# A change to a kernel

A Trainium2 kernel in raw Bass. Each change is traced through the code before it is run; then its result is given, and at the end why.

## The inputs

From the reference program:

~~~python
D_MODEL = 1024
BATCH = 1
SEQ = 256
DEPTH = 2
N_MIXERS = 2
MLA_HEADS = 8
MLA_Q_RANK = 384
MLA_KV_RANK = 256
MLA_NOPE_DIM = 128
MLA_ROPE_DIM = 64
MLA_V_DIM = 128
ROPE_THETA = 10000.0
MOBA_HEADS = 8
MOBA_HEAD_DIM = D_MODEL // MOBA_HEADS
MOBA_BLOCK = 256
MOBA_TOP_K = 3
REL_BUCKETS = 32
REL_MAX_DISTANCE = 1024
D_FF = 4 * D_MODEL
Q_BLOCK = 128
RMS_EPS = 1e-6
N_MLA_LAYERS = (DEPTH + 1) // 2
N_MOBA_LAYERS = DEPTH // 2
DEPTH_2 = 1
GRID_W = 64
CTX_LEN = 256
EPS = 1e-6
NA_HEADS = 8
HEAD_DIM = 64
NA_WIDTH = NA_HEADS * HEAD_DIM
NA_ROWS = 8
NA_COLS = 16
SSD_HEADS = 8
SSD_HEAD_DIM = 64
SSD_WIDTH = SSD_HEADS * SSD_HEAD_DIM
SSD_GROUPS = 2
SSD_STATE = 128
SSD_CONV = 3
SSD_CHUNK = 128
GN = SSD_GROUPS * SSD_STATE
XBC_WIDTH = SSD_WIDTH + 2 * GN
MIX_WIDTH = NA_WIDTH + SSD_WIDTH
IN_WIDTH = 3 * NA_WIDTH + SSD_WIDTH + XBC_WIDTH + 2 * SSD_HEADS
D_FF_2 = 2816
FFN_CONV = 3
_drawn_inputs = setup_inputs
def setup_inputs(seed=0):
    out = dict(first_inputs(seed))
    for name, value in second_inputs(seed + 1).items():
        if name != "x":
            out[name + "_2"] = value
    return out
def setup_inputs(seed=0):
    import zlib
    import numpy as np
    out = dict(_drawn_inputs(seed))
    spreads = {}
    factors = {'mla_q_a_norm': 5.154,
     'mla_kv_a_norm': 3.461,
     'mla_q_nope_norm': 5.835,
     'mla_q_rope_norm': 8.0,
     'mla_k_nope_norm': 7.248,
     'mla_k_rope_norm': 8.0,
     'moba_q_norm': 8.0,
     'moba_k_norm': 8.0,
     'ctx_2': 5.284,
     'ada_b_2': 4.563,
     'norm1_w_2': 3.671,
     'rpb_2': 8.0,
     'ssd_conv_b_2': 57.518,
     'a_log_2': 3.469,
     'ssd_d_2': 64.0,
     'ssd_norm_w_2': 5.502,
     'norm2_w_2': 3.37,
     'ffn_conv_b_2': 35.345}
    for name, (base, spread) in spreads.items():
        noise = np.random.default_rng([zlib.crc32(name.encode()), seed]).standard_normal(out[name].shape)
        drawn = base * np.exp(spread * noise) if base else spread * noise
        out[name] = __import__('jax').numpy.asarray(drawn.astype(out[name].dtype))
    for name, factor in factors.items():
        out[name] = (out[name] * factor).astype(out[name].dtype)
    return out
~~~

## The kernel

This version passes the check below. Parts that the changes do not touch are left out, as marked.

~~~python
import math
from contextlib import ExitStack
import numpy as np
import concourse.bass as bass
from concourse import mybir
F32 = mybir.dt.float32
F32R = mybir.dt.float32r
I32 = mybir.dt.int32
ALU = mybir.AluOpType
ACT = mybir.ActivationFunctionType
AX = mybir.AxisListType
P = 128
T = 256
D = 1024
KD = D // P
EPS = 1e-6
H = 8
QR, KVR, NOPE, ROPE, VD = 384, 256, 128, 64, 128
FF = 4096
BUCKETS = 32
NA = 512
# ... lines 22 to 33 left out
def starts(sizes):
    at, out = 0, {}
    for name, n in sizes.items():
        out[name] = at
        at += n
    out[None] = at
    return out
# ... lines 41 to 48 stand in the diff
        seq += [(0, s + 1)] if s + 1 < steps else []
        seq.append((1, s))
    return seq
SMALL = [("t5a", 6), ("h0", 4), ("t5b", 18), ("cT", 3), ("kpe", 1), ("qn", 4), ("kn", 4), ("qp", 2), ("att0", 24), ("m0", 4), ("d0", 4),
         ("h1", 4), ("q1", 4), ("k1", 4), ("att1", 24), ("m1", 4), ("d1", 4), ("hx", 4), ("dtrow", 1),
         ("cum", 1), ("cumcol", 1), ("later", 1), ("xsrow", 5), ("state", 2), ("cb", 2),
         ("nq", 2), ("nk", 2), ("na", 32), ("seg", 8), ("yoff", 4), ("yT", 2), ("m2", 4), ("d2", 4)]
def plan():
    small, at = {}, 0
    for name, n in SMALL:
        small[name] = at
        at += n
    chunk, unit, down = 0, 0, 0
    first_chunk, first_unit, released = {}, {}, []
    for name, n, units, group in GEMMS:
# ... lines 64 to 82 left out
        unit += units
        if name == "mlp0":
            first_unit["ada0"] = unit
            unit += 3
# ... lines 87 to 93 stand in the diff
MLPS = {"mlp0": "d0", "mlp1": "d1"}
GC, GU, RELEASED, SU = plan()
ROOTS = [(0, 2), (2, 8), (8, 40), (40, 56), (0, 2), (0, 2), (8, 40), (0, 2), (0, 2), (0, 2), (0, 2), (0, 2), (0, 2)]
HI0 = dict(h0=0, cT=4, m0=7, h1=11, m1=15, hc=19, hx=23, yT=27, m2=29)
# ... lines 98 to 103 stand in the diff
        seq.append(("P", h))
        if h + 3 < H:
            seq.append(("S", h + 3))
        seq.append(("O", h))
# ... lines 108 to 123 left out
def spread(ap, at, n):
    dims = [list(x) for x in ap.ap]
    dims.insert(1 + at, [0, n])
    return bass.AP(ap.tensor, ap.offset, dims)
def program(nc, weights, x_in, ctx_in, cols_in, rows_in, consts_in, select_in, pos_col_in, t5_pos_in, t5_cols_in, rpb_in, gates_dram,
            final_dram, t5_dram, out):
    with ExitStack() as stack:
# ... lines 131 to 137 left out
        x = sbuf("x", [P, 2, D])
        work = sbuf("work", [P, 6144])
        bias = sbuf("bias", [P, 4096])
        gates = sbuf("gates", [P, 2, D])
# ... lines 142 to 145 left out
        stat = sbuf("stat", [P, 384])
# ... lines 147 to 173 left out
        xn = view(work, 4096, 2, D)
# ... lines 175 to 192 left out
        nv = view(arena, 2048, 2, NA)
        ncv = view(arena, 3072, 2, NA)
# ... lines 195 to 219 left out
        def t5_rows(b):
            at = 8576 if b % 2 else 0
            return arena[0:32, at:at + T5N]
        CTX0 = 1
        def ctx_term(n, kk):
            at = (12288 if n % 2 else 2048) + 512 * kk
            return arena[:, at:at + 512]
        def act_pair(which, k, a, n):
            return tuple(acts[:, which, p, k * T + a:k * T + a + n] for p in range(2))
# ... lines 229 to 235 left out
        gemm_ready, down_used = sem("gemm_ready"), sem("chunk_used")
# ... lines 237 to 239 left out
        act_hi, act_lo = sem("activation_hi_ready"), sem("activation_lo_ready")
# ... lines 241 to 249 left out
        x_normed = [sem(f"x_normed{t}") for t in range(2)]
# ... lines 251 to 258 left out
        means_ready, roots_ready = sem("means_ready"), sem("roots_ready")
# ... lines 260 to 266 left out
        def gbank(u):
            return ps[u % 4]
        def sbank(u):
            return ps[4 + u % 4]
        def gemm_out(eng, u, i=None):
            eng.wait_ge(gemm_ready, u + 1 if i is None else 4 * i + (u + 1))
        def gemm_gone(eng, u):
            eng.wait_ge(gemm_free[u % 4], u // 4 + 1)
# ... lines 275 to 293 left out
        def released(eng, c, i=None, per=0):
            kind, value = RELEASED[c]
            semaphore = {"gemm": gemm_ready, "down": down_used, "small": small_ready}[kind]
# ... lines 297 to 302 left out
        CHUNKS = GC["glu"] + KF2
        def quarters_of(n):
            return att[:, 2048 + 512 * n:2560 + 512 * n].rearrange("p (a b) -> p a b", a=4)
        def tokens_of(which, part_, k, t):
            return acts[:, which, part_, :].rearrange("p (k n) -> p k n", n=T)[:, k:k + 4, t * P:(t + 1) * P]
        block = stack.enter_context(nc.Block())
        @block.sync
        def _(sp):
            sp.dma_start(x[:, :, :], x_in).then_inc(x_in_sb, 16)
            def load(name, j, i=None, pitch=0):
                c = GC[name] + j
                w, at = weights[name], j
                if c >= 2:
                    sp.wait_ge(lo_ready, c - 1 if i is None else pitch * i + (c - 1))
                src = w[at] if i is None else w[pitch * i + at]
# ... lines 318 to 337 left out
            for j in range(3):
                load("mlp1", j)
            sp.wait_ge(gemm_ready, GU["mlp1"])
            sp.dma_start(ctx, ctx_in).then_inc(ctx_in_sb, 16)
# ... lines 342 to 348 stand in the diff
            small_out(sp, SU["nk"] + 1)
            sp.dma_start(select, select_in).then_inc(select_in_sb, 16)
            load("out", 2)
            load("out", 3)
            load("glu", 0)
            load("glu", 1)
            sp.wait_ge(gemm_ready, GU["out"])
# ... lines 356 to 364 left out
            load("glu", 2)
            load_down(1)
            load("glu", 3)
            with sp.Fori(0, 4) as i:
                for step in range(2, 6):
                    load_down(step, i)
                    load("glu", step + 2, i, 4)
            load_down(18)
            load("glu", 20)
            load_down(19)
            load("glu", 21)
            load_down(20)
            load_down(21)
            for t in range(2):
                sp.wait_ge(out_ready, t + 1)
                sp.dma_start(out[:, t, :], xn[:, t, :]).then_inc(stored, 16)
            sp.wait_ge(stored, 32)
        @block.gpsimd
        def _(pool):
            pool.memset(half[:, :], -0.5).then_inc(pool_step, 1)
            pool.wait_ge(pool_step, 1)
            def roots(first, last):
                for n in range(first, last):
                    a, b = ROOTS[n]
                    pool.wait_ge(means_ready, n + 1)
                    pool.tensor_tensor(stat[:, a:b], stat[:, a:b], half[:, 0:b - a], ALU.pow).then_inc(roots_ready, 1)
# ... lines 391 to 393 left out
            roots(0, 5)
            pool.wait_ge(act_lo, LO["m0"])
# ... lines 396 to 421 left out
        def _(pe):
# ... lines 423 to 425 left out
            def gemm_start(u, i=None):
                if u >= 4:
                    pe.wait_ge(gemm_free[u % 4], u // 4 if i is None else i + u // 4)
            def weights_in(c, i=None, pitch=0):
                pe.wait_ge(lo_ready, c + 1 if i is None else pitch * i + (c + 1))
            def slot(c, kts, width):
                return tuple(split[:, c % 2, p, 0:kts * width].rearrange("p (k n) -> p k n", k=kts) for p in range(2))
            def product(out_, a, b, first, last):
                pe.matmul(out_, a[0], b[0], start=first, stop=False)
                pe.matmul(out_, a[0], b[1], start=False, stop=False)
                return pe.matmul(out_, a[1], b[0], start=False, stop=last)
            def flip(u, pieces, large=False):
# ... lines 438 to 441 left out
                ins.then_inc(gemm_ready if large else small_ready, 1)
            def rows_to_cols(name, norm=0):
                for t in range(2):
                    if norm:
                        pe.wait_ge(x_normed[t], norm)
# ... lines 447 to 451 left out
            def rows_units(c, u, kts, width, piece, lhs, group=1, i=None, pitch=0):
                pieces = range(0, width, piece)
                for g in range(group):
                    weights_in(c + g, i, pitch)
                    w = slot(c + g, kts, width)
                    for m, a in enumerate(pieces):
                        for t in range(len(lhs)):
# ... lines 459 to 465 left out
                            if g == group - 1:
                                ins.then_inc(gemm_ready, 1)
                    if g < group - 1:
                        ins.then_inc(down_used, 1)
            def rows_gemm(name, chunks, kts, width, piece, lhs, group=1):
                per = len(lhs) * (width // piece)
                for j in range(0, chunks, group):
                    rows_units(GC[name] + j, GU[name] + per * (j // group), kts, width, piece, lhs, group)
            def rows_of(which, kts=0):
                return [lambda k, t=t: act_pair(which, kts + k, t * P, P) for t in range(2)]
            def cols_unit(c, u, feats, which, i=None, pitch=0, start_=True):
# ... lines 477 to 482 left out
                ins.then_inc(gemm_ready, 1)
            def mlp(name, steps, tiles, turns, after=None):
# ... lines 485 to 489 left out
                def down(n, s, i=None):
                    weights_in(c0 + n, i, 8)
                    pe.wait_ge(act_lo, LO0[name] + s + 1 if i is None else 4 * i + (LO0[name] + s + 1))
# ... lines 493 to 503 left out
                    if i is not None or s < steps - 1:
                        ins.then_inc(down_used, 1)
# ... lines 506 to 545 left out
            pe.wait_ge(act_lo, LO["h0"])
# ... lines 547 to 583 left out
            rows_gemm("mla_o", 4, 4, 512, 512, rows_of(1), 2)
            rows_to_cols("m0", 1)
            pe.wait_ge(act_lo, LO["m0"])
            def modulation(layer, n):
                u = GU[f"ada{layer}"]
                if n == 29:
# ... lines 590 to 592 left out
                    gemm_start(u)
                    m = 0
                    for chunk in ((6, 7, 8, 9) if layer else (0, 1, 2, 3, 12, 13, 14, 15)):
                        for f in range(4):
                            ins = pe.matmul(gbank(u)[:, m:m + 1], part[:, chunk, f * P:(f + 1) * P],
                                            const("ones", 0, 1), start=True, stop=True)
                            m += 1
                    ins.then_inc(gemm_ready, 1)
                    for g, chunk in enumerate((10, 11) if layer else (4, 5)):
                        gemm_start(u + 1 + g)
                        pe.matmul(gbank(u + 1 + g)[:, :], const("ones"), part[:, chunk, :], start=True, stop=True)\
                            .then_inc(gemm_ready, 1)
            mlp("mlp0", 16, 2, 3, lambda n: modulation(0, n))
            rows_to_cols("h1", 2)
            pe.wait_ge(act_lo, LO["h1"])
# ... lines 608 to 621 left out
            causal_attention("att1", scores1, lambda t, h: qkv[:, t, 2 * D + h * P:2 * D + (h + 1) * P], H)
            for h in range(H):
                small_gone(pe, SU["att1"] + unit_c[("O", h)])
            rows_gemm("moba_o", 4, 4, 512, 512, rows_of(1), 2)
            rows_to_cols("m1", 3)
            pe.wait_ge(act_lo, LO["m1"])
            def modulation_and_context(n):
                modulation(1, n)
                if n == 30:
                    pe.wait_ge(normed, 4)
                    for t in range(2):
                        for half in range(2):
# ... lines 634 to 641 stand in the diff
            gemm_start(u)
            w = slot(c, KD, 16)
            for n in range(2):
                for k in range(KD):
                    ins = product(gbank(u)[0:16, T * n:T * n + T], tuple(p[:, k, :] for p in w),
                                  act_pair(n, k, 0, T), k == 0, k == KD - 1)
            ins.then_inc(gemm_ready, 1)
            for j in range(2):
                weights_in(GC["xs"] + j)
                for f in range(2):
                    cols_unit(GC["xs"] + j, GU["xs"] + 2 * j + f, (f, f), (0, 1))
                if j == 0:
                    gemm_gone(pe, GU["dt"])
# ... lines 655 to 659 left out
            weights_in(GC["bc"])
            for f in range(2):
                cols_unit(GC["bc"], GU["bc"] + f, (f, f), (0, 1))
            weights_in(GC["bc"] + 1)
            for f in range(2):
                cols_unit(GC["bc"] + 1, GU["bc"] + 2 + f, (f,), (0,))
            rows_gemm("q", 2, 4, 512, 512, both[:2], 2)
            for j in range(2):
                c, u = GC["k"] + j, GU["k"] + 3 * j
# ... lines 669 to 675 stand in the diff
            small_start(u)
            b = sbank(u)
            pe.matmul(b[0:16, 0:T], dA(0), const("upto"), start=True, stop=False)
# ... lines 679 to 729 left out
            for u in (GU["k"] + 2, GU["k"] + 5):
                gemm_gone(pe, u)
            for u in range(GU["v"], GU["v"] + 4):
                gemm_gone(pe, u)
            for kind, i in seq_w:
# ... lines 735 to 745 left out
                else:
# ... lines 747 to 756 left out
                    if i % 2:
                        ins.then_inc(gemm_ready, 1)
# ... lines 759 to 773 left out
            for h in range(H):
                pe.wait_ge(w_mat, h + 1)
                wm = Wm[:, h % 2, :]
                for t, parts in enumerate(([(0, 0), (384, 0), (512, 1)], [(128, 0), (256, 1), (640, 1)])):
# ... lines 778 to 780 left out
                    if h == H - 1:
                        ins.then_inc(gemm_ready, 1)
# ... lines 783 to 806 left out
            pe.wait_ge(act_lo, LO["m2"])
# ... lines 808 to 811 left out
            def down(s, i=None):
                pe.wait_ge(act_lo, LO0["glu"] + s + 1 if i is None else 4 * i + (LO0["glu"] + s + 1))
                pe.wait_ge(down_lo, s + 1 if i is None else 4 * i + (s + 1))
                at = 2 * (s % 2)
# ... lines 816 to 835 left out
        def _(act):
# ... lines 837 to 842 left out
            def copy(out_, in_, scale=None):
                if scale is None:
                    return act.activation(out_, in_, ACT.Copy)
                return act.activation(out_, in_, ACT.Copy, scale=scale)
            def split_hi(c, i=None, pitch=0):
# ... lines 848 to 850 left out
                copy(split[:, c % 2, 0, 0:n], raw[:, c % 2, 0:n]).then_inc(hi_ready, 1)
            def used(c, i=None, pitch=0):
                per = {"gemm": 4, "down": pitch // 2}.get(RELEASED[c][0], 0)
                released(act, c, i, per)
                if c + 2 < CHUNKS:
                    split_hi(c + 2, i, pitch)
            def empty(u, dst, n=512, scale=None, a=0):
                gemm_out(act, u)
                src = gbank(u)[:, a:a + n]
                copy(dst, src, scale).then_inc(gemm_free[u % 4], 1)
            def small_empty(u, dst, n=512, scale=None):
                small_out(act, u)
                copy(dst, sbank(u)[:, 0:n], scale).then_inc(small_free[u % 4], 1)
# ... lines 864 to 867 left out
            def pair_empty(u, dst, scale=None):
                small_out(act, u)
                copy(dst, halves(u), scale).then_inc(small_free[u % 4], 1)
            def cols_hi(name, which=0):
                for n in range(4):
                    if which:
                        gemm_gone(act, GU[name] + n)
                    else:
                        small_gone(act, SU[name] + n)
                    copy(tokens_of(which, 0, 4 * (n % 2), n // 2), quarters_of(n)).then_inc(act_hi, 1)
            def x_squares(units, ns, small=False, gated=None):
                for n in ns:
                    if gated is None:
                        (small_gone if small else gemm_gone)(act, units + n)
                    else:
                        act.wait_ge(x_added, gated + n + 1)
                    t, a = n % 2, 512 * (n // 2)
                    act.activation(xn[:, t, a:a + 512], x[:, t, a:a + 512], ACT.Square,
                                   accum_out=stat[:, 72 + n:73 + n]).then_inc(x_sq, 1)
            def norm_second_tile(root):
                act.wait_ge(roots_ready, root)
                copy(xn[:, 1, :], x[:, 1, :], stat[:, 1:2]).then_inc(x_normed[1], 1)
# ... lines 890 to 944 left out
            for n, fs in enumerate((2, 2, 1)):
# ... lines 946 to 950 left out
                ins.then_inc(act_hi, 1)
# ... lines 952 to 978 left out
            def causal_attention(name, count):
# ... lines 980 to 991 left out
                def head_out(h):
                    u = SU[name] + unit_c[("O", h)]
                    small_out(act, u)
                    copy(acts[:, 1, 0, h * T:(h + 1) * T], sbank(u)[:, 0:T]).then_inc(out_hi, 1)
# ... lines 996 to 1007 left out
            def all_used(name, n):
                for j in range(n):
                    used(GC[name] + j)
            def square_relu(name, beside=None, peel=0):
                def hidden(s, i=None):
                    u = GU[name] + s
                    act.activation(relu_t[:, s % 2, :], gbank(u)[:, :], ACT.Relu).then_inc(gemm_free[u % 4], 1)
# ... lines 1015 to 1021 left out
                    copy(hi, square_t[:, s % 2, :]).then_inc(hidden_hi, 1)
                mlp(name, 16, 3, hidden, beside, peel)
            project_to_x("mla_o")
            norm_second_tile(5)
            cols_hi("m0")
            used(GC["mla_o"] + 3)
            def ctx_products(n, i=None):
# ... lines 1029 to 1034 left out
                for kk in range(4):
                    k = 4 * (j % 2) + kk
                    ins = copy(ctx_term(j, kk), att[:, 2048 * (j % 2) + 512 * kk:2048 * (j % 2) + 512 * (kk + 1)],
# ... lines 1038 to 1041 left out
            x_squares(SU["d0"], range(4), True)
            norm_second_tile(6)
            cols_hi("h1")
            used(GC["mlp0"] + 31)
            c0, u0 = GC["qkv"], GU["qkv"]
            with act.Fori(0, 2) as i:
                for j in range(4):
                    used(c0 + j, i, 4)
                    for m in range(j - 1, j + 1) if j % 2 else ():
# ... lines 1051 to 1053 left out
                        act.activation(att[:, 512 * (m % 2):512 * (m % 2) + 512], gbank(u)[:, :], ACT.Square)\
                            .then_inc(sq_ready, 1)
                        copy(qkv[:, m % 2, bass.ds(i * 1024 + 512 * (m // 2), 512)], gbank(u)[:, :])\
                            .then_inc(gemm_free[u % 4], 1)
            for j in range(4):
                used(c0 + 8 + j)
                for m in range(j - 1, j + 1) if j % 2 else ():
                    empty(u0 + 8 + m, qkv[:, m % 2, 2048 + 512 * (m // 2):2560 + 512 * (m // 2)])
# ... lines 1062 to 1064 left out
                pair_empty(SU["k1"] + n, pair(k1T, n), col("moba_k"))
            causal_attention("att1", H)
            project_to_x("moba_o")
            norm_second_tile(8)
# ... lines 1069 to 1079 stand in the diff
            def softplus():
                act.wait_ge(sp_abs, 1)
                act.activation(tmp(2), tmp(1), ACT.Exp, scale=-1.0).then_inc(sp_exp, 1)
                act.activation(stat[:, 80:96], row("a_log"), ACT.Exp).then_inc(a_exp, 1)
                act.wait_ge(sp_u, 1)
                act.activation(tmp(4), tmp(3), ACT.Ln).then_inc(sp_ln, 1)
            used(GC["dt"])
            for j in range(4):
                if j == 1:
                    softplus()
                used(GC["xs"] + j)
                for n in (2 * j, 2 * j + 1):
                    u, y, m = conv_units[n]
                    gemm_out(act, u)
                    act.activation(y, gbank(u)[:, 0:m], ACT.Identity, scale=col("conv_w", 3 * n + 1, 1),
                                   bias=col("conv_b", n, 1)).then_inc(conv_mid, 1)
                for n in (2 * j, 2 * j + 1):
                    u, y, m = conv_units[n]
                    gemm_gone(act, u)
                    act.activation(y, y, ACT.Silu).then_inc(conv_act, 1)
            all_used("q", 2)
            for j in range(2):
                used(GC["k"] + j)
                u = GU["k"] + 3 * j + 2
                gemm_out(act, u)
                copy(nkT[:, 2 * j:2 * j + 2, T:2 * T], gbank(u)[:, :].rearrange("p (a b) -> p a b", a=2))\
                    .then_inc(gemm_free[u % 4], 1)
            all_used("z", 2)
            for t in range(2):
# ... lines 1109 to 1117 stand in the diff
            small_out(act, u)
            act.activation(tmp(7), sbank(u)[:, 0:64], ACT.Exp).then_inc(small_free[u % 4], 1)
            for n in range(5):
# ... lines 1121 to 1128 left out
            def pair_out(p):
                gemm_out(act, GU["na_o"] + p)
                copy(acts[:, 1, 0, p * T:(p + 1) * T], gbank(GU["na_o"] + p)[:, 0:T]).then_inc(out_hi, 1)
            for i in range(2 * H + 1):
# ... lines 1133 to 1138 left out
                if i:
# ... lines 1140 to 1142 left out
                    copy(view(att, 2048 + 1024 * (h % 2), 4, T)[:, :, t * P:(t + 1) * P], halves(u, 4, P))\
# ... lines 1144 to 1150 left out
            for n in range(2):
                u = SU["yT"] + n
                small_out(act, u)
                for a in range(2):
                    k = 4 + 2 * n + a
                    ins = copy(acts[:, 1, 0, k * T:(k + 1) * T], sbank(u)[:, T * a:T * (a + 1)],
                               col("ssd_norm", 2 * n + a, 1))
                ins.then_inc(act_hi, 1)
            project_to_x("out", 0)
            norm_second_tile(12)
            cols_hi("m2")
            used(GC["out"] + 3)
            def glu(s, i=None):
                u, b, k = GU["glu"] + s, s % 2, 0 if i is None else i
                w = cols[:, bass.ds(12 * k + (CA["fconv_w"] + 3 * s + 1), 1)]
                bb = cols[:, bass.ds(4 * k + (CA["fconv_b"] + s), 1)]
                released(act, GC["glu"] + s, i, 4)
                act.activation(gact[:, b, :], gbank(u)[:, 0:T], ACT.Identity, scale=w, bias=bb).then_inc(glu_mid, 1)
                if s + 2 < KF2:
                    split_hi(GC["glu"] + s + 2, i, 4)
# ... lines 1171 to 1173 left out
                copy(acts[:, 1, 0, 512 * b:512 * b + T], prod_t[:, b, :]).then_inc(hidden_hi, 1)
# ... lines 1175 to 1177 left out
                copy(split_down[:, 0, :], raw_down[:, b, :]).then_inc(down_hi, 1)
            glu(0)
            with act.Fori(0, 4) as i:
                for s in range(1, 5):
                    glu(s, i)
            for s in range(17, KF2):
                glu(s)
            x_squares(SU["d2"], range(4), gated=4)
        @block.vector
        def _(v):
# ... lines 1188 to 1194 stand in the diff
                    a += n
                    if (n, width) != widths[-1] or a - at != sum(w[0] for w in widths):
                        step(ins)
# ... lines 1198 to 1203 stand in the diff
                                            op1=ALU.add, accum_out=stat[:, at:at + 1]))
            def norm_rows(src, dst, junk):
                for t in range(2):
                    sum_squares(src[:, t, :], junk[:, t, :], t)
                settle()
# ... lines 1209 to 1219 stand in the diff
            def split_lo(c, i=None, pitch=0):
                v.wait_ge(hi_ready, c + 1 if i is None else pitch * i + (c + 1))
                n = chunk_width(c)
                v.tensor_tensor(split[:, c % 2, 1, 0:n], raw[:, c % 2, 0:n], split[:, c % 2, 0, 0:n].bitcast(F32),
                                ALU.subtract).then_inc(lo_ready, 1)
            def used(c, i=None, pitch=0):
                if c + 2 < CHUNKS:
                    split_lo(c + 2, i, pitch)
            def all_used(name, n):
                for j in range(n):
                    used(GC[name] + j)
            def cols_scale(name, n, gain, shift=None, large=False):
                u, k = (GU if large else SU)[name] + n, 4 * (n % 2)
                free = (gemm_free if large else small_free)[u % 4]
                dst = quarters_of(n)
                (gemm_out if large else small_out)(v, u)
                src = (gbank if large else sbank)(u)[:, :].rearrange("p (a b) -> p a b", a=4)
# ... lines 1237 to 1243 left out
            def cols_lo(name, n, which=0):
                k, t = 4 * (n % 2), n // 2
                v.wait_ge(act_hi, HI0[name] + n + 1)
                v.tensor_tensor(tokens_of(which, 1, k, t), quarters_of(n), tokens_of(which, 0, k, t).bitcast(F32),
                                ALU.subtract).then_inc(act_lo, 1)
                if n == 3:
                    v.wait_ge(act_lo, LO[name])
            def cols_out(name, gain, shift=None):
                for n in range(5):
                    if n < 4:
                        cols_scale(name, n, gain, shift)
                    if n:
                        cols_lo(name, n - 1)
            def scaled_lo(name, n, k0, tiles, gain, hi):
                u = SU[name] + n
                v.wait_ge(act_hi, hi)
                for a in range(tiles):
                    at = (k0 + a) * T
                    ins = v.scalar_tensor_tensor(acts[:, 1, 1, at:at + T], sbank(u)[:, a * T:(a + 1) * T],
                                                 gain[:, a:a + 1], acts[:, 1, 0, at:at + T].bitcast(F32),
                                                 ALU.mult, ALU.subtract)
# ... lines 1265 to 1267 left out
            def add_units(units, ns, small=False, gate=None):
                free, bank = (small_free, sbank) if small else (gemm_free, gbank)
                for n in ns:
# ... lines 1271 to 1281 left out
                if gate is not None:
# ... lines 1283 to 1286 left out
                    v.wait_ge(x_added, 4 * gate + max(ns) + 1)
# ... lines 1288 to 1368 left out
            widths = ((0, QR), (QR, KVR), (QR + KVR, ROPE))
# ... lines 1370 to 1401 left out
            for n in range(16):
# ... lines 1403 to 1417 left out
                at = (8 if n < 8 else 40) + 8 * t + 2 * p
                if n < 8:
                    step(v.tensor_reduce(stat[:, at + 16:at + 18], sq[:, :, NOPE:192], AX.X, ALU.add))
                v.tensor_reduce(stat[:, at:at + 2], sq[:, :, 0:NOPE], AX.X, ALU.add).then_inc(sq_used, 1)
# ... lines 1422 to 1488 left out
            def square_relu(name):
                def hidden(s, i=None):
# ... lines 1491 to 1496 left out
                    v.tensor_tensor(acts[:, 1, 1, 512 * b:512 * b + 512], square_t[:, b, :],
                                    acts[:, 1, 0, 512 * b:512 * b + 512].bitcast(F32), ALU.subtract)\
                        .then_inc(act_lo, 1)
# ... lines 1500 to 1525 left out
            def gate_out(u, g):
                gemm_out(v, u)
                dst = gates[:, g // 2, 512 * (g % 2):512 * (g % 2) + 512]
                v.tensor_tensor(dst, gbank(u)[:, :], dst, ALU.add).then_inc(gemm_free[u % 4], 1)
            def modulation(layer, n):
# ... lines 1531 to 1534 left out
                if layer == 0:
                    step(v.tensor_tensor(adac[:, 0:16], gbank(u)[:, 0:16], col("ada_cols", 0, 16), ALU.add))
                    v.tensor_tensor(adac[:, 32:48], gbank(u)[:, 16:32], col("ada_cols", 0, 16), ALU.add)\
                        .then_inc(gemm_free[u % 4], 1)
                else:
                    v.tensor_tensor(adac[:, 16:32], gbank(u)[:, 0:16], col("ada_cols", 16, 16), ALU.add)\
                        .then_inc(gemm_free[u % 4], 1)
                settle()
                gemm_gone(v, u)
# ... lines 1544 to 1553 left out
            norm_x(2)
            cols_out("h1", col("attn_norm", 8, 8))
            used(GC["mlp0"] + 31)
            with v.Fori(0, 2) as i:
                for j in range(4):
                    used(GC["qkv"] + j, i, 4)
# ... lines 1560 to 1564 left out
            used(GC["qkv"] + 8)
            v.wait_ge(sq_used, 24)
            inverse_rms(8, [(32, P)])
            for u in range(8):
                gemm_gone(v, GU["qkv"] + u)
            for t in range(2):
                used(GC["qkv"] + 9 + t)
                qk = qkv[:, t, 0:2 * D].rearrange("p (h d) -> p h d", d=P)
# ... lines 1573 to 1577 left out
            used(GC["qkv"] + 11)
            v.wait_ge(t5_bias_in, 64)
            causal_attention("att1", 1.0 / math.sqrt(P), lambda h: bias[:, 384 * h:384 * h + 384], H)
            project_to_x("moba_o")
            norm_x(3)
            cols_out("m1", col("mlp_norm", 8, 8))
# ... lines 1584 to 1604 stand in the diff
            u = GU["dt"]
            gemm_out(v, u)
            v.tensor_copy(cum, gbank(u)[0:16, :]).then_inc(gemm_free[u % 4], 1)
            conv_units = [(GU["xs"] + f, xsT[:, f, :], 2) for f in range(4)] \
                + [(GU["bc"] + g, BT[:, g, :], 2) for g in range(2)] + [(GU["bc"] + 2 + g, CT[:, g, :], 1) for g in range(2)]
            def outer_taps(n):
                u, y, m = conv_units[n]
                if n % 2 == 0:
                    used(GC["xs"] + n // 2)
                v.wait_ge(conv_mid, n + 1)
                y = y.rearrange("p (a b) -> p a b", a=m)
                src = gbank(u)[:, 0:m * T].rearrange("p (a b) -> p a b", a=m)
# ... lines 1617 to 1639 left out
            for op, b in ((ALU.subtract, lz), (ALU.mult, mk), (ALU.add, lz)):
# ... lines 1641 to 1652 left out
            for n, (u, t, at, heads_) in enumerate(rotated):
                if n == 0:
                    all_used("q", 2)
                elif n in (2, 4):
                    used(GC["k"] + n // 2 - 1)
                gemm_out(v, u)
                src = gbank(u)[:, 0:64 * heads_].rearrange("p (h d) -> p h d", d=64)
# ... lines 1660 to 1668 left out
                gemm_gone(v, u)
                dst = nqk[:, t, at:at + 64 * heads_].rearrange("p (h d) -> p h d", d=64)
                step(v.tensor_tensor(dst[:, :, 0:32], tm[0], tm[1], ALU.subtract))
                ins = v.tensor_tensor(dst[:, :, 32:64], tm[2], tm[3], ALU.add)
                if n == len(rotated) - 1:
                    ins.then_inc(nqk_ready, 1)
                else:
# ... lines 1676 to 1682 stand in the diff
            u = SU["cumcol"]
            small_out(v, u)
            v.tensor_copy(stat[:, 256:320], sbank(u)[:, 0:64]).then_inc(small_free[u % 4], 1)
# ... lines 1686 to 1728 left out
            def pair_lo(p):
                u = GU["na_o"] + p
                v.wait_ge(out_hi, 2 * H + p + 1)
                v.tensor_tensor(acts[:, 1, 1, p * T:(p + 1) * T], gbank(u)[:, 0:T],
                                acts[:, 1, 0, p * T:(p + 1) * T].bitcast(F32), ALU.subtract)\
# ... lines 1734 to 1784 left out
            for t in range(2):
                u = GU["y"] + t
                gemm_out(v, u)
                v.tensor_tensor(yrow[:, t, :], gbank(u)[:, :], yrow[:, t, :], ALU.add).then_inc(gemm_free[u % 4], 1)
# ... lines 1789 to 1817 left out
            def glu(s, i=None):
# ... lines 1819 to 1836 left out
                v.wait_ge(hidden_hi, 4 * k + (HID0["glu"] + s + 1))
                v.tensor_tensor(acts[:, 1, 1, 512 * b:512 * b + T], prod_t[:, b, :],
                                acts[:, 1, 0, 512 * b:512 * b + T].bitcast(F32), ALU.subtract).then_inc(act_lo, 1)
# ... lines 1840 to 1851 left out
            sum_squares_of_x(6)
            v.wait_ge(final_in, 16)
            for t in range(2):
                v.scalar_tensor_tensor(xn[:, t, :], x[:, t, :], stat[:, t:t + 1], final, ALU.mult, ALU.mult)\
# ... lines 1856 to 1887 left out
def kernel(**inputs):
# ... lines 1889 to 1891 left out
    def chunks(w, kts, width):
        k, n = w.shape
        w = w.reshape(k // (P * kts), kts, P, n // width, width)
        return np.ascontiguousarray(w.transpose(3, 0, 2, 1, 4).reshape(-1, P, kts * width))
    w2 = g["w_in_2"][0]
    up, nf = g["ffn_w_up_2"][0], FF2 // P
    glu_up = np.concatenate([chunks(up[:, :FF2], KD, P).reshape(nf, P, KD, P),
                             chunks(up[:, FF2:], KD, P).reshape(nf, P, KD, P)], 3).reshape(nf, P, SLOT)
    def mlp(layer):
        parts = (chunks(g["mlp_w_in"][layer], KD, 256), chunks(g["mlp_w_out"][layer], 2, D))
        return np.stack([parts[down][step] for down, step in alternate(FF // 256)])
    ada = g["ada_w_2"][0].reshape(2, 4, P, 12, 512).transpose(3, 0, 2, 1, 4).reshape(24, P, 2048)
    weights = {
        "mla_in": chunks(g["mla_w_in"][0], 4, 352), "mla_uq": chunks(g["mla_w_uq"][0], 3, 384),
        "mla_ukv": chunks(g["mla_w_ukv"][0], 2, 1024), "mla_o": chunks(g["mla_w_o"][0], 4, 512),
        "mlp0": mlp(0), "qkv": chunks(g["moba_w_qkv"][0], 4, 512), "moba_o": chunks(g["moba_w_o"][0], 4, 512),
# ... lines 1908 to 1914 stand in the diff
        return a.reshape(-1, P).T
    ada_b = g["ada_b_2"][0].reshape(6, D)
    col = {
        "attn_norm": tiles(g["attn_norm"]), "mlp_norm": tiles(g["mlp_norm"]),
# ... lines 1919 to 1941 left out
    rpb_l = np.empty((2, 64, 2, H, 4, 64), np.float32)
# ... lines 1943 to 1947 left out
    t5_pos = np.empty((4, BUCKETS, 448), np.int32)
# ... lines 1949 to 1951 left out
    for q in range(4):
# ... lines 1953 to 1955 left out
        for m in range(2):
            at = P * m + 32 * q
            t5_pos[q, :, 384 + 32 * m:416 + 32 * m] = pos[at:at + 32]
            t5_pos[q, BUCKETS - 1, 384 + 32 * m:416 + 32 * m] = -np.arange(at, at + 32)
    t5_cols[0, :, 65] = np.tile(table[0], 4)
    rows_tiled = lambda a: np.ascontiguousarray(a.reshape(2, P, D).transpose(1, 0, 2))
    data = {
        "x": rows_tiled(g["x"][0]), "ctx": rows_tiled(g["ctx_2"][0]),
        "cols": np.ascontiguousarray(np.concatenate([col[k] for k in COLS], 1)),
        "rows": np.concatenate([row[k].reshape(-1) for k in ROWS])[None],
        "consts": consts, "select": select,
        "pos_col": np.ascontiguousarray(g["positions"].reshape(2, P).T), "t5_pos": t5_pos.reshape(P, 448),
        "t5_cols": t5_cols.reshape(P, 66),
        "rpb": np.ascontiguousarray(rpb_l.reshape(P, 4096)),
        "gates": np.ascontiguousarray(ada_b[[2, 5]].reshape(1, 2 * D)), "final": g["final_norm_w_2"].reshape(1, D),
# ... lines 1971 to 1986 left out
~~~

## The check

Each version is built for the chip and then run in the instruction-level simulator with its race detector on. The run must end, and the outputs must be finite and agree with the reference within bounds. A version can fail by a data race, a semaphore race, a deadlock, NaN or inf, wrong values, a read of memory that it has not written, or a refusal by the build. The simulator fills memory that was never written with NaN and refuses most reads of bytes that still belong to an earlier tile.

## Change 1, to the kernel above

~~~diff
--- before.py
+++ after.py
@@ -41,8 +41,8 @@
 CA, RA, KA = starts(COLS), starts(ROWS), starts(CONSTS)
 GEMMS = [("mla_in", 4, 4, 2), ("mla_uq", 4, 8, 1), ("mla_ukv", 2, 8, 1), ("mla_o", 4, 4, 2), ("mlp0", 32, 16, 1),
          ("qkv", 12, 12, 2), ("moba_o", 4, 4, 2), ("mlp1", 32, 16, 1),
-         ("dt", 1, 1, 1), ("xs", 2, 4, 1), ("bc", 2, 4, 1), ("q", 2, 2, 2), ("k", 2, 6, 1), ("z", 2, 2, 2),
-         ("v", 2, 4, 2), ("out", 4, 4, 2), ("glu", 22, 22, 1)]
+         ("v", 2, 4, 2), ("dt", 1, 1, 1), ("xs", 2, 4, 1), ("bc", 2, 4, 1), ("q", 2, 2, 2), ("k", 2, 6, 1), ("z", 2, 2, 2),
+         ("out", 4, 4, 2), ("glu", 22, 22, 1)]
 def alternate(steps):
     seq = [(0, 0), (0, 1), (1, 0)]
     for s in range(1, steps):
@@ -87,7 +87,7 @@
         if name == "mlp1":
             first_unit["ada1"], first_unit["hc"] = unit, unit + 3
             unit += 7
-        if name == "v":
+        if name == "z":
             first_unit["na_o"], first_unit["y"] = unit, unit + 4
             unit += 6
     return first_chunk, first_unit, released, small
@@ -98,6 +98,7 @@
 LO = dict(h0=4, m0=8, h1=28, m1=32, hc=52, hx=56, m2=60)
 LO0 = dict(mlp0=8, mlp1=32, glu=60)
 HID0 = dict(mlp0=0, mlp1=16, glu=32)
+HC_ORDER = (1, 3, 0, 2)
 def causal_order():
     seq = [("S", 0), ("S", 1), ("S", 2)]
     for h in range(H):
@@ -342,7 +343,7 @@
             load_mlp("mlp1", 3, 3)
             sp.wait_ge(ada_used, 24)
             sp.dma_start(bias[:, :], rpb_in).then_inc(rpb_loaded, 16)
-            for name in ("dt", "xs", "bc", "q", "k", "z", "v"):
+            for name in ("v", "dt", "xs", "bc", "q", "k", "z"):
                 load_all(name)
             load("out", 0)
             load("out", 1)
@@ -634,8 +635,29 @@
                             flip(GU["hc"] + 2 * t + half,
                                  [(P * f, ctx[:, t, (4 * half + f) * P:(4 * half + f + 1) * P]) for f in range(4)], True)
             mlp("mlp1", 16, 2, 3, modulation_and_context)
+            def values(c, which):
+                for t in range(2):
+                    n = GU["v"] + t + (0 if which else 2)
+                    if c == 0:
+                        gemm_start(n)
+                    for k in range(4):
+                        ins = product(gbank(n)[:, :], act_pair(which, 4 * (1 - c) + k, t * P, P),
+                                      tuple(p[:, k, :] for p in slot(GC["v"] + c, 4, 512)),
+                                      c == 0 and k == 0, c == 1 and k == 3)
+                    if c:
+                        ins.then_inc(gemm_ready, 1)
+                if c == 0 and not which:
+                    ins.then_inc(down_used, 1)
+            weights_in(GC["v"])
+            pe.wait_ge(act_lo, LO["hc"] - 2)
+            values(0, 1)
             rows_to_cols("hx", 4)
+            weights_in(GC["v"] + 1)
+            pe.wait_ge(act_lo, LO["hc"])
+            values(1, 1)
             pe.wait_ge(act_lo, LO["hx"])
+            values(0, 0)
+            values(1, 0)
             both = rows_of(0) + rows_of(1)
             c, u = GC["dt"], GU["dt"]
             weights_in(c)
@@ -669,7 +691,6 @@
                 rows_units(c, u, KD, 256, 256, both[:2])
                 cols_unit(c, u + 2, (0, 1), (1, 1))
             rows_gemm("z", 2, 4, 512, 512, both[:2], 2)
-            rows_gemm("v", 2, 4, 512, 512, both, 2)
             pe.wait_ge(dA_ready, 1)
             dA = lambda t: stat[:, 160 + 16 * t:176 + 16 * t]
             u = SU["cum"]
@@ -1069,11 +1090,22 @@
             cols_hi("m1")
             used(GC["moba_o"] + 3)
             square_relu("mlp1")
-            x_squares(SU["d1"], range(4), True)
-            cols_hi("hc", 1)
+            def context_hi(ns):
+                for n in ns:
+                    gemm_gone(act, GU["hc"] + n)
+                    copy(tokens_of(1, 0, 4 * (n % 2), n // 2), quarters_of(n)).then_inc(act_hi, 1)
+            context_hi(HC_ORDER[:2])
+            x_squares(SU["d1"], range(3), True)
+            used(GC["mlp1"] + 31)
+            x_squares(SU["d1"], (3,), True)
+            context_hi(HC_ORDER[2:])
             norm_second_tile(10)
+            for t in range(2):
+                empty(GU["v"] + t, ncv[:, t, :])
             cols_hi("hx")
-            used(GC["mlp1"] + 31)
+            all_used("v", 2)
+            for t in range(2):
+                empty(GU["v"] + 2 + t, nv[:, t, :])
             conv_units = [(GU["xs"] + f, xsT[:, f, :], 512) for f in range(4)] \
                 + [(GU["bc"] + g, BT[:, g, :], 512) for g in range(2)] \
                 + [(GU["bc"] + 2 + g, CT[:, g, :], 256) for g in range(2)]
@@ -1109,9 +1141,6 @@
                 u = GU["z"] + t
                 gemm_out(act, u)
                 act.activation(sz[:, t, :], gbank(u)[:, :], ACT.Silu).then_inc(gemm_free[u % 4], 1)
-            all_used("v", 2)
-            for m in range(4):
-                empty(GU["v"] + m, (nv if m < 2 else ncv)[:, m % 2, :])
             small_gone(act, SU["cumcol"])
             act.activation(stat[:, 320:384], stat[:, 256:320], ACT.Exp).then_inc(ecum_ready, 1)
             u = SU["later"]
@@ -1188,7 +1217,7 @@
             st = Steps(v, dve_step)
             step, settle = st.step, st.settle
             roots = []
-            def inverse_rms(at, widths):
+            def means_of(at, widths):
                 a = at
                 for n, width in widths:
                     ins = v.tensor_scalar(stat[:, a:a + n], stat[:, a:a + n], 1.0 / width, EPS, ALU.mult, ALU.add)
@@ -1198,6 +1227,8 @@
                 ins.then_inc(means_ready, 1)
                 roots.append((at, a))
                 assert roots[-1] == ROOTS[len(roots) - 1]
+            def inverse_rms(at, widths):
+                means_of(at, widths)
                 v.wait_ge(roots_ready, len(roots))
             def sum_squares(src, junk, at):
                 step(v.tensor_tensor_reduce(out=junk, in0=src, in1=src, scale=1.0, scalar=0.0, op0=ALU.mult,
@@ -1209,11 +1240,14 @@
                 inverse_rms(0, [(2, D)])
                 for t in range(2):
                     v.tensor_scalar(dst[:, t, :], src[:, t, :], stat[:, t:t + 1], None, ALU.mult).then_inc(normed, 1)
-            def sum_squares_of_x(norm):
+            def sum_squares_of_x(norm, beside=None):
                 v.wait_ge(x_sq, 4 * norm)
                 step(v.tensor_tensor(stat[:, 0:2], stat[:, 72:74], stat[:, 74:76], ALU.add))
                 settle()
-                inverse_rms(0, [(2, D)])
+                means_of(0, [(2, D)])
+                if beside:
+                    beside()
+                v.wait_ge(roots_ready, len(roots))
             def norm_x(norm):
                 sum_squares_of_x(norm)
                 v.tensor_scalar(xn[:, 0, :], x[:, 0, :], stat[:, 0:1], None, ALU.mult).then_inc(x_normed[0], 1)
@@ -1584,21 +1618,29 @@
             used(GC["moba_o"] + 3)
             v.wait_ge(ctx_in_sb, 16)
             norm_rows(ctx, ctx, xn)
+            def context_lo(ms):
+                for m in ms:
+                    n = HC_ORDER[m]
+                    v.wait_ge(act_hi, HI0["hc"] + m + 1)
+                    v.tensor_tensor(tokens_of(1, 1, 4 * (n % 2), n // 2), quarters_of(n),
+                                    tokens_of(1, 0, 4 * (n % 2), n // 2).bitcast(F32), ALU.subtract).then_inc(act_lo, 1)
+            sum_squares_of_x(4, lambda: used(GC["mlp1"] + 31))
+            v.tensor_scalar(xn[:, 0, :], x[:, 0, :], stat[:, 0:1], None, ALU.mult).then_inc(x_normed[0], 1)
             def modulation_and_context(n):
                 modulation(1, n)
                 if n == 30:
                     for m in range(4):
                         cols_scale("hc", m, adac[:, 64:72], adac[:, 32:40], True)
+                    context_lo((0, 1))
             mlp("mlp1", 16, 3, 12, square_relu("mlp1"), lambda n, i=None: ada_half(1, n, i), after=modulation_and_context)
             add_units(SU["d1"], range(4), small=True)
-            norm_x(4)
-            for n in range(4):
-                cols_lo("hc", n, 1)
+            context_lo((2, 3))
             for layer in range(2):
                 for g in range(2):
                     gemm_gone(v, GU[f"ada{layer}"] + 1 + g)
+            v.wait_ge(act_lo, LO["hc"])
             cols_out("hx", adac[:, 48:56], adac[:, 0:8])
-            used(GC["mlp1"] + 31)
+            all_used("v", 2)
             z_, az, ez, uz, lz, se, mk = (tmp(k) for k in range(7))
             dt = stat[:, 96:160]
             used(GC["dt"])
@@ -1676,7 +1718,6 @@
                     step(ins)
             settle()
             all_used("z", 2)
-            all_used("v", 2)
             u = SU["cum"]
             small_out(v, u)
             v.tensor_copy(cum, sbank(u)[0:16, :]).then_inc(small_free[u % 4], 1)
@@ -1908,7 +1949,7 @@
         "mlp1": mlp(1), "ada": np.ascontiguousarray(ada), "dt": chunks(w2[:, 3072:], 8, 16),
         "xs": chunks(w2[:, 2048:2560], 8, 256), "bc": chunks(w2[:, 2560:3072], 8, 256),
         "q": chunks(w2[:, 0:512], 4, 512), "k": chunks(w2[:, 512:1024], 8, 256),
-        "v": chunks(w2[:, 1024:1536], 4, 512), "z": chunks(w2[:, 1536:2048], 4, 512),
+        "v": np.ascontiguousarray(chunks(w2[:, 1024:1536], 4, 512)[::-1]), "z": chunks(w2[:, 1536:2048], 4, 512),
         "out": chunks(g["w_out_2"][0], 4, 512), "glu": glu_up, "glu_down": chunks(g["ffn_w_down_2"][0], 1, D),
     }
     def tiles(a):
~~~

### Trace

1. The hunks in order.
   - GEMMS: `v` moves ahead of `dt`, so chunk and unit numbers shift.
   - `plan`: `na_o` and `y` now follow `z`.
   - `HC_ORDER` is new.
   - sync: `v` is loaded first.
   - PE: `values` replaces the `v` `rows_gemm`, reading `acts` and writing gemm banks, with `gemm_ready` and `down_used`.
   - ACT: `context_hi` comes in two halves, `used(GC["mlp1"] + 31)` moves, and `nv`/`ncv` are evacuated early.
   - DVE: `inverse_rms` is split into `means_of` plus a wait; `sum_squares_of_x` gains `beside`.
   - DVE: `context_lo` is new; the norm-4 code and the `used` calls move.
   - Host: the `v` chunks are reversed.

2. Units. The sums are mla 4+8+8+4=24, mlp0 24..39, ada0 40..42, qkv 43..54, moba_o 55..58, mlp1 59..74, ada1 75..77, hc 78..81. Then `v` is 82..85, dt 86, xs 87, bc 91, q 95, k 97, z 103..104, na_o 105..108, y 109..110, out 111. Before the change `v` was 101..104, so na_o and out keep their numbers. Does `sp.wait_ge(gemm_ready, GU["out"])` still fit? Yes, at 111.

3. Chunks. The sums are 14 for mla, 46 after mlp0, 58 after qkv, 62 after moba_o; mlp1 is 62..93, `v` 94..95, dt 96. The sync loads run v, dt, xs and so on in the same order, so `lo_ready` at `c - 1` stays monotone.

4. `values` on PE. Context units are 82 and 83 (`which`=1), banks 2 and 3; x units are 84 and 85, banks 0 and 1. `gemm_start(82)` waits `gemm_free[2]` at 20, met when hc unit 78 is drained. The increments come as 83, 84 after `values(1, 1)` and 85, 86 after `values(1, 0)`, which agrees with `gemm_out`. The `start` flag is set only at c=0, k=0, and each unit has its own bank, so no other group clears its bits. Slot 94 is last read by `values(0, 0)`, where the single `down_used` increment sits. The Trainium skill's TensorE page says matmuls complete in program order, so this increment covers the earlier reads.

5. Reversed weights. Chunk 0 now holds features 512..1023, and `4 * (1 - c) + k` gives k=4..7 for c=0 and 0..3 for c=1. HC_ORDER (1, 3, 0, 2) produces k=4..7 for both token tiles first. `LO["hc"] - 2` is 50, after 48 counts through mlp1's hidden steps and two context pieces. The values fit if the pieces come in that order.

6. ACT order. After `square_relu("mlp1")` come two context pieces (act_hi 20, 21), then three `x_squares` of d1, `used(93)`, the fourth square, and two more pieces (22, 23). `x_squares(SU["d1"], ...)` calls `small_gone`, which waits for the vector engine to drain the d1 banks. On DVE that draining is `add_units(SU["d1"], range(4), small=True)`.

7. DVE placement of norm 4. The printed order is:
   `norm_rows(ctx, ctx, xn)`, then `def context_lo`, then `sum_squares_of_x(4, lambda: used(GC["mlp1"] + 31))`, then the `xn` scale, then `def modulation_and_context`, then `mlp("mlp1", ...)`, then `add_units(SU["d1"], ...)`.
   The call is at block level, not inside a function, so it is issued ahead of the mlp. The removed `norm_x(4)` stood after `add_units`. Question: can the first line of the call, `v.wait_ge(x_sq, 4 * norm)`, that is x_sq >= 16, be met there?

8. Counting x_sq. `x_squares` adds one per unit, four per norm. The DVE calls fix the count: `norm_x(2)` after d0 waits 8, `norm_x(3)` after moba_o waits 12, and the last `sum_squares_of_x(6)` after d2 waits 24. So mla_o brings 4, d0 8, moba_o 12, d1 16, out 20, d2 24. Counts 13..16 come only from the d1 squares on ACT.

9. Following those squares. ACT issues them after `square_relu("mlp1")` and after `context_hi(HC_ORDER[:2])`. The first piece needs `gemm_gone(act, GU["hc"] + 1)`, which is freed by DVE `cols_scale("hc", ...)` inside `modulation_and_context`, called by DVE's mlp. The squares need `small_gone` of d1, freed by DVE's `add_units`. Both lie behind the stalled DVE wait. PE's `down` also waits `act_lo`, which DVE's hidden step increments, again behind it. The Trainium skill gives VectorE a strict FIFO queue, so nothing after the wait passes it.

10. Could another increment help? `x_squares(SU["d2"], ..., gated=4)` is at the end of ACT's stream, and out's squares come after d1's. Neither comes earlier. ACT, PE and DVE therefore all stop with x_sq at 12, on every schedule.

11. Other questions, briefly. The `means_of` split keeps `assert roots[-1] == ROOTS[...]`: the ctx norm and norm 4 both use (0, 2), so moving one early raises nothing. Had the call been placed after `add_units`, `beside` would meet `hi_ready` 96 from ACT's `used(93)`, which precedes the fourth square. The hidden buffer width inside `mlp` is in left-out lines and cannot be checked for overlap with k=4..7; it does not matter if mlp1 never proceeds.

12. Weighing. The renumbering, the reversed chunks and the `values` counters agree. The wait of step 7 needs results of the mlp that the same engine issues later, with no other source of x_sq. Because it is certain and is met before any of the new context accesses, the forecast is a hang.

Verdict before the run: it deadlocks (chance of passing: 3 in 100).

### Result

The version deadlocked.

~~~text
DeadlockException: Deadlock detected!
simulate(): machine quiescent with 14 timeline(s) still parked — deadlock:
  Core 0: PE waits for DVE, DVE waits for ACT, ACT waits for PE.
  The program has branches, so an instruction said to be still to come may never run.
  Core 0: PE is stuck at I-2511 (EventSemaphore, just before kernel.py:435): w_lo_ready (Sem109) is 64 and must be >= 65. DVE I-7084 (TensorTensor, kernel.py:1257) would add 1, but comes 2 instructions after I-7080, where DVE is stuck; 40 more instructions would add to it.
  Core 0: DVE is stu
~~~

## Trying a fix

Steps 7 to 10 found this fault: PE lacks `w_lo_ready` 65 (it is 64), because DVE I-7084 lies behind the stall at I-7080; DVE's own line is cut. The norm-4 call and its `xn` scale belong after `add_units(SU["d1"], ...)`, which feeds the squares.

~~~diff
--- before.py
+++ after.py
@@ -1625,6 +1625,4 @@
                     v.tensor_tensor(tokens_of(1, 1, 4 * (n % 2), n // 2), quarters_of(n),
                                     tokens_of(1, 0, 4 * (n % 2), n // 2).bitcast(F32), ALU.subtract).then_inc(act_lo, 1)
-            sum_squares_of_x(4, lambda: used(GC["mlp1"] + 31))
-            v.tensor_scalar(xn[:, 0, :], x[:, 0, :], stat[:, 0:1], None, ALU.mult).then_inc(x_normed[0], 1)
             def modulation_and_context(n):
                 modulation(1, n)
@@ -1635,4 +1633,6 @@
             mlp("mlp1", 16, 3, 12, square_relu("mlp1"), lambda n, i=None: ada_half(1, n, i), after=modulation_and_context)
             add_units(SU["d1"], range(4), small=True)
+            sum_squares_of_x(4, lambda: used(GC["mlp1"] + 31))
+            v.tensor_scalar(xn[:, 0, :], x[:, 0, :], stat[:, 0:1], None, ALU.mult).then_inc(x_normed[0], 1)
             context_lo((2, 3))
             for layer in range(2):
~~~

After the move, `add_units` frees the d1 banks, ACT's four squares bring `x_sq` to 16, and `used(GC["mlp1"] + 31)` on ACT precedes the fourth square, so the `beside` call finds `hi_ready` 96. `ROOTS` keeps its order. The remaining risk is what the hang hid: the early `nv` and `ncv` writes into `arena`, and `context_lo((0, 1))` inside the left-out `mlp`. The counts agree, so a pass is likelier than not. Chance of passing: 84 in 100.

The patched version passed the check.

The pass confirms the order `add_units`, norm 4, `context_lo((2, 3))` in the simulator; the patched version was not run on a chip. The patch cures the fault: the wait now follows the work that feeds it. It adds no wait. It gives up only the place of the call ahead of `mlp`, which could not work, and `beside` still sits between the means and the wait for the root. No second place needs mending. The pass covers the hunks together and proves none alone.

## Why change 1 failed

The rule comes from the code: a wait must not precede, on its own engine, the work on which its increment depends. Before the change `norm_x(4)` stood after `add_units(SU["d1"], range(4), small=True)`, and that order protected it. The VectorE queue is strict FIFO by the Trainium skill, so a chip would hang too (not run).

The trace in hindsight. Steps 7 to 9 decided it, and they hold. Step 11 is wrong in an aside: it says the hidden buffer's width is in left-out lines, but `square_relu` prints the slice `acts[:, 1, 1, 512 * b:512 * b + 512]`, which is 512 columns; only the line that sets `b` is left out. ACT indexes `square_t` by `s % 2`, so `b` is likely 0 or 1 and the hidden slices end at column 1024, where k=4 begins; the pass shows no overlap caught there. Step 11's other aside, on a call placed after `add_units`, agrees with the patched version. Step 9 named `act_lo` as a block for PE in `down`; PE stopped sooner, at a wait for split weights. Recounted and agreeing: `v` units 82 to 85, chunks 94 and 95, `gemm_free[2]` at 20, act_lo 50, act_hi 20 to 23, x_sq 16. The pass of the patched version settles, in the simulator, the reversed chunks, the unit renumbering and the `values` counters taken together.

To carry over. When code that contains a wait is moved earlier on an in-order engine, trace the increments its wait needs back to their sources and check that none depends, directly or through other engines, on instructions the same engine issues after the wait.
